# Recurrent-state layout and update in the mixer stage: per-head state blocks, one outer-product matmul per tile, and the order of the first branch products

A Trainium2 kernel in raw Bass, reviewed for correctness before it was run.

## The reference

~~~python
import jax, jax.numpy as jnp
from jax import lax
import numpy as np
D_MODEL = 1024
BATCH = 1
SEQ = 1024
DEPTH = 1
DEC_BATCH = 1
DEC_SEQ = 64
PAST_LEN = 1024
CHUNK = 64
NORM_EPS = 1e-6
LOG_FLOOR = 1e-30
HG_HEADS = 4
HG_DK = 128
HG_DV = 128
HG_KW = HG_HEADS * HG_DK
HG_W = HG_HEADS * HG_DV
GLA_HEADS = 4
GLA_DK = 64
GLA_DV = 128
GLA_KW = GLA_HEADS * GLA_DK
GLA_W = GLA_HEADS * GLA_DV
GLA_GATE_RANK = 16
GLA_GATE_NORM = 16.0
IN_SPLITS = (HG_KW, HG_KW, HG_W, HG_W, GLA_KW, GLA_KW, GLA_W, GLA_W, GLA_GATE_RANK, D_MODEL, D_MODEL)
IN_COLS = sum(IN_SPLITS)
N_GROUPS = 4
EXPERTS_PER_GROUP = 8
N_EXPERTS = N_GROUPS * EXPERTS_PER_GROUP
TOPK_IN_GROUP = 2
D_EXPERT = 512
MOE_BLOCK = 128
kernel_name = 'hybrid_hgrn2_gla_hmoe_stream_step'
def rms_norm(x, g):
    xf = x.astype(jnp.float32)
    y = xf * lax.rsqrt(jnp.mean(xf * xf, axis=-1, keepdims=True) + NORM_EPS)
    return (y * g.astype(jnp.float32)).astype(x.dtype)
def gated_head_norm(o, g, gate):
    o = o.astype(jnp.float32)
    o = o * lax.rsqrt(jnp.mean(o * o, axis=-1, keepdims=True) + NORM_EPS) * g.astype(jnp.float32)
    return o * jax.nn.silu(gate.astype(jnp.float32))
def chunked_gated_linear_attention(q, k, v, log_a, s0):
    B, L, H, dk = q.shape
    dv = v.shape[-1]
    C = min(CHUNK, L)
    n = L // C
    def to_chunks(t):
        return t.astype(jnp.float32).reshape(B, n, C, H, t.shape[-1]).transpose(1, 0, 3, 2, 4)
    causal = jnp.tril(jnp.ones((C, C), dtype=bool))[:, :, None]
    causal_f = causal.astype(jnp.float32)
    def step(S, inp):
        qc, kc, vc, gc = inp
        b = jnp.cumsum(gc, axis=2)
        o_inter = jnp.einsum('bhtk,bhkv->bhtv', qc * jnp.exp(b), S)
        diff = b[:, :, :, None, :] - b[:, :, None, :, :]
        decay = jnp.exp(jnp.where(causal, diff, 0.0)) * causal_f
        scores = jnp.einsum('bhtk,bhsk,bhtsk->bhts', qc, kc, decay)
        o = o_inter + jnp.einsum('bhts,bhsv->bhtv', scores, vc)
        b_last = b[:, :, -1, :]
        S = jnp.exp(b_last)[..., None] * S + jnp.einsum(
            'bhsk,bhsv->bhkv', kc * jnp.exp(b_last[:, :, None, :] - b), vc)
        return S, o
    S, o = lax.scan(step, s0.astype(jnp.float32),
                    (to_chunks(q), to_chunks(k), to_chunks(v), to_chunks(log_a)))
    o = o.transpose(1, 0, 3, 2, 4).reshape(B, L, H, dv)
    return o, S
def token_mixer(h, s_hg, s_gla, lb, w_in, hg_onorm, w_gk2, b_gk, gla_onorm, w_br_a, w_br_b, w_out):
    B, L, _ = h.shape
    split_at = np.cumsum(IN_SPLITS)[:-1].tolist()
    hq, hf, hi, hog, gq, gk, gv, gog, glr, ga, gb = jnp.split(h @ w_in, split_at, axis=-1)
    def heads(t, n_h):
        return t.reshape(B, L, n_h, -1)
    z = heads(hf, HG_HEADS).astype(jnp.float32)
    lbh = lb.reshape(HG_HEADS, HG_DK)
    f = lbh + (1.0 - lbh) * jax.nn.sigmoid(z)
    log_f = jnp.log(jnp.maximum(f, LOG_FLOOR))
    k_hg = (1.0 - lbh) * jax.nn.sigmoid(-z)
    q_hg = jax.nn.silu(heads(hq, HG_HEADS).astype(jnp.float32)) * (HG_DK ** -0.5)
    o_hg, s_hg_new = chunked_gated_linear_attention(q_hg, k_hg, heads(hi, HG_HEADS), log_f, s_hg)
    o_hg = gated_head_norm(o_hg, hg_onorm, heads(hog, HG_HEADS)).reshape(B, L, HG_W).astype(h.dtype)
    log_g = jax.nn.log_sigmoid((glr @ w_gk2 + b_gk).astype(jnp.float32)) / GLA_GATE_NORM
    q_gla = heads(gq, GLA_HEADS).astype(jnp.float32) * (GLA_DK ** -0.5)
    o_gla, s_gla_new = chunked_gated_linear_attention(
        q_gla, heads(gk, GLA_HEADS), heads(gv, GLA_HEADS), heads(log_g, GLA_HEADS), s_gla)
    o_gla = gated_head_norm(o_gla, gla_onorm, heads(gog, GLA_HEADS)).reshape(B, L, GLA_W).astype(h.dtype)
    merged = jax.nn.sigmoid(ga) * (o_hg @ w_br_a) + jax.nn.sigmoid(gb) * (o_gla @ w_br_b)
    return merged @ w_out, s_hg_new.astype(s_hg.dtype), s_gla_new.astype(s_gla.dtype)
def routed_experts(xf, eid, wts, w_gate, w_up, w_down):
    T, D = xf.shape
    A = T * TOPK_IN_GROUP
    flat_e = eid.reshape(A).astype(jnp.int32)
    order = jnp.argsort(flat_e)
    sorted_e = flat_e[order]
    counts = jnp.zeros((N_EXPERTS,), jnp.int32).at[flat_e].add(1)
    starts = jnp.cumsum(counts) - counts
    padded = (counts + MOE_BLOCK - 1) // MOE_BLOCK * MOE_BLOCK
    pad_end = jnp.cumsum(padded)
    pad_start = pad_end - padded
    dest = pad_start[sorted_e] + jnp.arange(A, dtype=jnp.int32) - starts[sorted_e]
    n_blocks = -(-A // MOE_BLOCK) + N_EXPERTS
    buf = jnp.zeros((n_blocks * MOE_BLOCK, D), xf.dtype).at[dest].set(xf[order // TOPK_IN_GROUP])
    block_e = jnp.minimum(
        jnp.searchsorted(pad_end, jnp.arange(n_blocks, dtype=jnp.int32) * MOE_BLOCK, side='right'),
        N_EXPERTS - 1)
    def expert_block(args):
        xb, e = args
        return (jax.nn.silu(xb @ w_gate[e]) * (xb @ w_up[e])) @ w_down[e]
    yb = lax.map(expert_block, (buf.reshape(n_blocks, MOE_BLOCK, D), block_e)).reshape(-1, D)
    y_assign = jnp.zeros((A, D), yb.dtype).at[order].set(yb[dest])
    return jnp.einsum('tkd,tk->td', y_assign.reshape(T, TOPK_IN_GROUP, D), wts.astype(yb.dtype))
def hierarchical_moe(h, w_rg, b_rg, w_re, b_re, w_e_gate, w_e_up, w_e_down):
    B, L, D = h.shape
    xf = h.reshape(B * L, D)
    p_group = jax.nn.softmax((xf @ w_rg + b_rg).astype(jnp.float32), axis=-1)
    gp, gi = lax.top_k(p_group, 1)
    le = (xf @ w_re + b_re).astype(jnp.float32).reshape(-1, N_GROUPS, EXPERTS_PER_GROUP)
    le_sel = jnp.take_along_axis(le, gi[:, :, None], axis=1)[:, 0]
    ve, ie = lax.top_k(jax.nn.softmax(le_sel, axis=-1), TOPK_IN_GROUP)
    wts = gp * ve / jnp.sum(ve, axis=-1, keepdims=True)
    eid = gi * EXPERTS_PER_GROUP + ie
    y = routed_experts(xf, eid, wts, w_e_gate, w_e_up, w_e_down)
    return y.reshape(B, L, D).astype(h.dtype)
def run_trunk(x, c, s_hg_all, s_gla_all, lbs, w_ada, b_ada, norm_mix, norm_ffn, w_in, hg_onorm,
              w_gk2, b_gk, gla_onorm, w_br_a, w_br_b, w_out, w_rg, b_rg, w_re, b_re,
              w_e_gate, w_e_up, w_e_down, norm_final):
    new_hg, new_gla = [], []
    for l in range(DEPTH):
        mod = jax.nn.silu(c) @ w_ada[l] + b_ada[l]
        sh1, sc1, g1, sh2, sc2, g2 = jnp.split(mod[:, None, :], 6, axis=-1)
        h = rms_norm(x, norm_mix[l]) * (1.0 + sc1) + sh1
        m, s_hg, s_gla = token_mixer(h, s_hg_all[l], s_gla_all[l], lbs[l], w_in[l], hg_onorm[l],
                                     w_gk2[l], b_gk[l], gla_onorm[l], w_br_a[l], w_br_b[l], w_out[l])
        x = x + g1 * m
        h = rms_norm(x, norm_ffn[l]) * (1.0 + sc2) + sh2
        x = x + g2 * hierarchical_moe(h, w_rg[l], b_rg[l], w_re[l], b_re[l],
                                      w_e_gate[l], w_e_up[l], w_e_down[l])
        new_hg.append(s_hg)
        new_gla.append(s_gla)
    return rms_norm(x, norm_final), jnp.stack(new_hg), jnp.stack(new_gla)
def setup_inputs(seed: int = 0) -> dict:
    key = jax.random.key(seed)
    ks = jax.random.split(key, 32)
    f32 = jnp.float32
    def nrm(k, shape, scale):
        return jax.random.normal(k, shape, f32) * scale
    D = D_MODEL
    return {
        'x_prompt': nrm(ks[0], (BATCH, SEQ, D), 1.0),
        'x_sample': nrm(ks[1], (DEC_BATCH, DEC_SEQ, D), 1.0),
        'c_prompt': nrm(ks[2], (BATCH, D), 1.0),
        'c_sample': nrm(ks[3], (DEC_BATCH, D), 1.0),
        'state_hgrn': nrm(ks[4], (DEPTH, DEC_BATCH, HG_HEADS, HG_DK, HG_DV), 0.5),
        'state_gla': nrm(ks[5], (DEPTH, DEC_BATCH, GLA_HEADS, GLA_DK, GLA_DV), 2.0),
        'w_ada': nrm(ks[6], (DEPTH, D, 6 * D), 0.5 * D ** -0.5),
        'b_ada': nrm(ks[7], (DEPTH, 6 * D), 0.02),
        'norm_mix': 1.0 + nrm(ks[8], (DEPTH, D), 0.02),
        'norm_ffn': 1.0 + nrm(ks[9], (DEPTH, D), 0.02),
        'w_in': nrm(ks[10], (DEPTH, D, IN_COLS), D ** -0.5),
        'hg_lb': nrm(ks[11], (DEPTH, HG_KW), 0.5),
        'hg_onorm': 1.0 + nrm(ks[12], (DEPTH, HG_DV), 0.02),
        'w_gk2': nrm(ks[13], (DEPTH, GLA_GATE_RANK, GLA_KW), GLA_GATE_RANK ** -0.5),
        'b_gk': nrm(ks[14], (DEPTH, GLA_KW), 0.1),
        'gla_onorm': 1.0 + nrm(ks[15], (DEPTH, GLA_DV), 0.02),
        'w_br_a': nrm(ks[16], (DEPTH, HG_W, D), HG_W ** -0.5),
        'w_br_b': nrm(ks[17], (DEPTH, GLA_W, D), GLA_W ** -0.5),
        'w_out': nrm(ks[18], (DEPTH, D, D), D ** -0.5),
        'w_rg': nrm(ks[19], (DEPTH, D, N_GROUPS), D ** -0.5),
        'b_rg': nrm(ks[20], (DEPTH, N_GROUPS), 0.01),
        'w_re': nrm(ks[21], (DEPTH, D, N_EXPERTS), D ** -0.5),
        'b_re': nrm(ks[22], (DEPTH, N_EXPERTS), 0.01),
        'w_e_gate': nrm(ks[23], (DEPTH, N_EXPERTS, D, D_EXPERT), D ** -0.5),
        'w_e_up': nrm(ks[24], (DEPTH, N_EXPERTS, D, D_EXPERT), D ** -0.5),
        'w_e_down': nrm(ks[25], (DEPTH, N_EXPERTS, D_EXPERT, D), D_EXPERT ** -0.5),
        'norm_final': 1.0 + nrm(ks[26], (D,), 0.02),
    }
def reference(x_prompt, x_sample, c_prompt, c_sample, state_hgrn, state_gla, w_ada, b_ada, norm_mix,
              norm_ffn, w_in, hg_lb, hg_onorm, w_gk2, b_gk, gla_onorm, w_br_a, w_br_b, w_out, w_rg, b_rg,
              w_re, b_re, w_e_gate, w_e_up, w_e_down, norm_final):
    sm = jax.nn.softmax(hg_lb.astype(jnp.float32), axis=0)
    lbs = jnp.clip(jnp.cumsum(sm, axis=0) - sm[0], 0.0, 1.0)
    weights = (w_ada, b_ada, norm_mix, norm_ffn, w_in, hg_onorm, w_gk2, b_gk, gla_onorm, w_br_a, w_br_b,
               w_out, w_rg, b_rg, w_re, b_re, w_e_gate, w_e_up, w_e_down, norm_final)
    bp = x_prompt.shape[0]
    s_hg0 = jnp.zeros((DEPTH, bp, HG_HEADS, HG_DK, HG_DV), x_prompt.dtype)
    s_gla0 = jnp.zeros((DEPTH, bp, GLA_HEADS, GLA_DK, GLA_DV), x_prompt.dtype)
    y_prompt, hg_prompt, gla_prompt = run_trunk(x_prompt, c_prompt, s_hg0, s_gla0, lbs, *weights)
    y_sample, hg_sample, gla_sample = run_trunk(x_sample, c_sample, state_hgrn, state_gla, lbs, *weights)
    return (y_prompt, y_sample, hg_prompt, gla_prompt, hg_sample, gla_sample)
_drawn_inputs = setup_inputs
def setup_inputs(seed=0):
    import zlib
    import numpy as np
    out = dict(_drawn_inputs(seed))
    spreads = {}
    factors = {'state_hgrn': 8.0,
     'norm_ffn': 5.388,
     'hg_onorm': 8.0,
     'gla_onorm': 8.0,
     'b_rg': 8.0,
     'b_re': 8.0,
     'norm_final': 2.776}
    for name, (base, spread) in spreads.items():
        noise = np.random.default_rng([zlib.crc32(name.encode()), seed]).standard_normal(out[name].shape)
        drawn = base * np.exp(spread * noise) if base else spread * noise
        out[name] = __import__('jax').numpy.asarray(drawn.astype(out[name].dtype))
    for name, factor in factors.items():
        out[name] = (out[name] * factor).astype(out[name].dtype)
    return out
~~~

## The kernel before

This version passed the check below.

Parts that the change does not touch are left out, as marked.

~~~python
from contextlib import ExitStack
from dataclasses import dataclass
from typing import Callable
import numpy as np
import concourse.bass as bass
from concourse import mybir
F32 = mybir.dt.float32
F32R = mybir.dt.float32r
BF16 = mybir.dt.bfloat16
I32 = mybir.dt.int32
U32 = mybir.dt.uint32
ALU = mybir.AluOpType
ACT = mybir.ActivationFunctionType
AX = mybir.AxisListType
P = 128
D = 1024
KD = D // P
T_PROMPT = 1024
T_SAMPLE = 64
T = T_PROMPT + T_SAMPLE
NT = T_PROMPT // P
TILES = [(i * P, P) for i in range(NT)] + [(T_PROMPT, T_SAMPLE)]
COLS = [(0, 364), (364, 364), (728, 360)]
DV = 128
HG_HEADS, HG_DK = 4, 128
GLA_HEADS, GLA_DK, RANK = 4, 64, 16
IN_COLS = 5648
Q_HG, Z_HG, V_HG, G_HG, Q_GLA, K_GLA, V_GLA, G_GLA, LR, GATE_A, GATE_B = (
    0, 512, 1024, 1536, 2048, 2304, 2560, 3072, 3584, 3600, 4624)
EPS = 1e-6
LOG_FLOOR = float(np.log(np.float32(1e-30)))
HALVES = (64, 32, 16, 8, 4, 2, 1)
NL = len(HALVES)
SB, NSB = 32, NL - 1
START = 20
MERGED_AT = 229344 - 8 * KD * T
# ... lines 37 to 47 left out
class Stage:
# ... lines 49 to 55 left out
    def sb(self, name, shape, dtype=F32, side="left"):
        self.starts[name] = -(-self.nc.sbuf_base // 32) * 32
        return self.ctx.enter_context(self.nc.sbuf_tensor(f"{self.name}_{name}", shape, dtype, side=side))
# ... lines 59 to 64 left out
    def psum(self, name, shape, dtype=F32):
        return self.ctx.enter_context(self.nc.psum_tensor(f"{self.name}_psum_{name}", shape, dtype))
    def sem(self, name):
        s = self.nc.alloc_semaphore(f"{self.name}_{name}")
        self.sems.append(s)
        return s
    def soft_sem(self, name):
        s = self.nc.alloc_semaphore(f"{self.name}_{name}")
# ... lines 73 to 106 left out
def condition(nc, a, s, h, h_hi, h_lo, ident, eps, spaces):
    AC = 512
    FIRST = 2 * D // AC
    GROUPS = [(0, 3), (3, 6), (6, NT + 1)]
    NXN, NHF, HK = 3, 6, KD // 2
    THIRDS = [[(c0, min(c0 + n, T_PROMPT) - c0, 0)] + ([(T_PROMPT, c0 + n - T_PROMPT, 1)] if c0 + n > T_PROMPT else []) for c0, n in COLS]
    PIECES = [(half * HK + k, c) for half in range(2) for c in range(len(COLS)) for k in range(HK)]
    TILES_OF = [-(-(c0 + n) // P) for c0, n in COLS]
# ... lines 115 to 129 left out
    ORDER = [0, 2, 1, 3]
# ... lines 131 to 250 left out
    def newton(dve, i):
        V = nc.vector
# ... lines 253 to 286 left out
    def prepare(dve):
        V = nc.vector
# ... lines 289 to 378 left out
def mixers(nc, a, h, h_hi, h_lo, m_hi, m_lo, merged, ident, mod_d, mix_d, gate_d, outs, consts, ahead):
    UNITS = [("gla", 0), ("gla", 1), ("hg", 0), ("hg", 1), ("hg", 2), ("hg", 3)]
    NU, NC = len(UNITS), len(COLS)
    SUB = [2 if kind == "gla" else 1 for kind, _ in UNITS]
    NS = [(NT + 1) * n for n in SUB]
    HG = [kind == "hg" for kind, _ in UNITS]
    NX = [4 if kind == "gla" else 2 for kind, _ in UNITS]
    AX_ = [2 if kind == "gla" else 1 for kind, _ in UNITS]
    def total(per, u):
        return sum(per[:u])
    N_HG = [total([int(x) for x in HG], u) for u in range(NU + 1)]
    J0, H0, G0 = ([total(per, u) for u in range(NU + 1)] for per in (NS, SUB, NX))
    N_GLA = [u - N_HG[u] for u in range(NU + 1)]
# ... lines 392 to 426 left out
    with Stage(nc, "x") as s:
        ones, mean, filled_in = s.sb("ones", [P, P]), s.sb("mean", [P, P]), s.sem("filled_in")
        w = s.sb("w", [P, 2, KD, P])
        w_hi, w_lo = s.sb("w_hi", [P, 2, KD, P], F32R), s.sb("w_lo", [P, 2, KD, P], F32R)
        x = [s.sb(f"x{i}", [P, T]) for i in range(2)]
        t1, tg = s.sb("t1", [P, T]), s.sb("tg", [P, T])
        v0, g0 = s.sb("v0", [P, T]), s.sb("g0", [P, T])
        eb_last = s.sb("eb_last", [P, 2, NT + 1])
        tok = s.sb("tok", [P, 2, 3, P])
        diag, near, sc = s.sb("diag", [P, 2, SB, NSB]), s.sb("near", [P, 2, SB]), s.sb("sc", [P, 2, P])
        s.sb("under_rows", [P, 448])
        state = s.sb("state", [P, 4, DV])
        lr_w, lr = s.sb("lr_w", [P, KD, RANK]), s.sb("lr", [2 * RANK, T])
        lr_both = s.sb("lr_both", [P, KD, 2 * RANK], F32R)
        gk2, b_gk = s.sb("gk2", [2 * RANK, 2 * P]), s.sb("b_gk", [P, 2])
        assert nc.sbuf_base <= MERGED_AT
        k = [s.sb(f"k{i}", [P, T]) for i in range(2)]
        q, b, ke, qe = s.sb("q", [P, T]), s.sb("b", [P, T]), s.sb("ke", [P, T]), s.sb("qe", [P, T])
        v, g = [v0, s.sb("v1", [P, T])], [g0, s.sb("g1", [P, T])]
        lev = s.sb("lev", [P, NL, T])
        s.sb("rest", [P, 64])
# ... lines 448 to 493 left out
        LATE_FIRST, LATE_CHUNKS = 2 * D // 512, {3: (0, 3), 4: (3, 6), 5: (6, 8)}
# ... lines 495 to 498 left out
                late_at.setdefault(points[len(points) * i_ // (4 * (jb - ja))], []).append(p)
        w_cols = a["w_in"].rearrange("l (k p) c -> p (l k) c", p=P)
        w_branch = [a[name].rearrange("l (k p) c -> p (l k) c", p=P) for name in ("w_br_a", "w_br_b")]
        w_out = a["w_out"].rearrange("l (k p) c -> p (l k) c", p=P)
        NB, LAST, MIX_ROWS = KD // 2, HG_HEADS - 1, [4, 5, 6, 7, 0, 1, 2]
        bank_a, bank_b = [p_sc[:, 0], p_sc[:, 1], p_o[:, 1]], [p_proj[:, 0], p_proj[:, 1], p_o[:, 0]]
        starts = {kind: a[name].rearrange("l b h k v -> (l b h k) v") for kind, name in (("hg", "state_hgrn"), ("gla", "state_gla"))}
        def kept(u, name):
            return (place[(u, name), NC - 1] + 1)
        def out_landed(u, sub):
            return 16 * (sum(1 for n in SUB[:u] if n > sub))
        @block.sync
        def _(sp):
            cond.loads(sp)
            col = column(*loads[0])
            sp.dma_start(w[:, 0], w_cols[:, :, col:col + P]).then_inc(w_in[0], 16)
            cond.last_rows(sp)
            cond.more_loads(sp)
            sp.dma_start(lr_w[:, :, :], w_cols[:, :, LR:LR + RANK]).then_inc(lr_in, 16)
            for part in range(2):
                sp.dma_start(gk2[part * RANK:(part + 1) * RANK, :], a["w_gk2"][0]).then_inc(lr_in, 16)
            sp.dma_start(b_gk[:, :], a["b_gk"].rearrange("l (u p) -> p (l u)", p=P), allow_slow_non_contiguous=True).then_inc(lr_in, 16)
            for n, (u, name) in list(enumerate(loads))[1:]:
                col = column(u, name)
# ... lines 523 to 539 left out
            def branch_weights(i):
                n = len(loads) + i
                sp.wait_ge(w_lo_done, n - 1)
                for half in range(2):
                    sp.dma_start(w[:, n % 2, half * NB:(half + 1) * NB], w_branch[half][:, :, i * P:(i + 1) * P]).then_inc(w_in[n % 2], 16)
            def gate_rows(i):
                for half in range(2):
# ... lines 547 to 552 left out
            gate_rows(0)
            sp.wait_ge(late_kept, len(LATE_CHUNKS))
            for r in range(4):
                sp.dma_start(mod_rows[:, LATE_FIRST:, r, :], late_mod[32 * r:32 * r + 2]).then_inc(late_out, 16)
            sp.wait_ge(proj_done, len(order))
            sp.wait_ge(o_out[0], out_landed(NU - 1, 0))
            for n, row in enumerate(MIX_ROWS):
                sp.dma_start(land[:, row, :], mix_d[row]).then_inc(land_in[n // NB], 16)
            branch_weights(2)
            sp.wait_ge(last_scaled, NC)
            sp.wait_ge(x_dve, G0[NU])
            gate_rows(1)
            sp.wait_ge(gate_out[1], 16 * (G0[NU] // 2))
            gate_rows(2)
            for i in range(3, KD):
                branch_weights(i)
                sp.wait_ge(piece_done, (i - 1) * NC)
                gate_rows(i)
                if i == 3:
                    sp.wait_ge(o_kept, J0[NU])
                    sp.wait_ge(state_ready, NU * (NT + 1))
                    sp.wait_ge(state_out, 16 * (2 * NU))
                if i >= 4:
                    sp.dma_start(ahead["w"][:, i - 4, :], w_out[:, i - 4, :]).then_inc(ahead["w_in"][i - 4], 16)
            for k_ in range(2):
                sp.wait_ge(ahead["lo_done"], k_ + 1)
                sp.dma_start(ahead["w"][:, k_, :], w_out[:, 4 + k_, :]).then_inc(ahead["w_in"][k_], 16)
            sp.wait_ge(late_out, 64)
        @block.gpsimd
        def _(pool):
            cond.set_up(pool)
# ... lines 584 to 599 left out
            def branch_high(i):
                n = len(loads) + i
                pool.wait_ge(w_in[n % 2], 16 * (len(loads) // 2 + 2 * (i // 2 + 1)))
                if i < 2:
                    pool.wait_ge(proj_done, place[loads[n - 2], NC - 1] + 1)
# ... lines 605 to 609 left out
            for n, row in enumerate(MIX_ROWS):
                pool.wait_ge(land_in[n // NB], 16 * NB if n < NB else 16 * (len(MIX_ROWS) - NB))
                nc.gpsimd.tensor_copy(h_hi[:, row, :], land[:, row, :]).then_inc(mix_hi_done, 1)
            for i in range(2, KD):
                branch_high(i)
        @block.tensor
        def _(pe):
            def project(u, name, c):
# ... lines 618 to 620 left out
                if name == "logit":
                    i = UNITS[u][1]
                    nc.tensor.matmul(p_proj[:, e % 2, 0:n], gk2[:, i * P:(i + 1) * P], lr[:, c0:c0 + n],
                                     start=True, stop=True).then_inc(proj_done, 1)
                    return
                i = load_no[u, name]
# ... lines 627 to 632 left out
            def late_ada(u, name, c):
                for p in late_at.get((u, name, c), ()):
# ... lines 635 to 637 left out
                    if p == 4 * LATE_CHUNKS[u][0]:
                        pe.wait_ge(state_ready, u * (NT + 1))
                    for i in range(2):
                        for r in range(4):
# ... lines 642 to 669 left out
                m.then_inc(sc_done, 1)
            def outputs(u, j):
                i, sub = divmod(j, SUB[u])
                t0, n = TILES[i]
                ch = slice(sub * (P // SUB[u]), (sub + 1) * (P // SUB[u]))
                po = p_o[:, j % 2, 0:n]
                vt = tok[:, i % 2, 1 + sub, :]
                if sub == 0:
                    reach(pe, tok_kept, u * (NT + 1) + i + 1)
                    if i == 0:
                        reach(pe, state_zero, u + 1)
                    if i == NT:
                        reach(pe, state_in, 16 * (u + 1))
                    reach(pe, state_ready, u * (NT + 1) + i)
                reach(pe, o_kept, J0[u] + j - 1)
                reach(pe, sc_ready, J0[u] + j + 1)
                nc.tensor.matmul(po, state[ch, i % 2 if i < NT else 2, :], qe[ch, t0:t0 + n], start=True, stop=False)
                rows = slice(0, P if SUB[u] == 2 else n)
                nc.tensor.matmul(po, vt[rows, :], sc[rows, j % 2, 0:n], start=False, stop=True).then_inc(o_done, 1)
                nc.tensor.matmul(p_u[ch, 0:DV], tok[0:n, i % 2, 0, ch], vt[0:n, :], start=True, stop=True).then_inc(u_done, 1)
            def mean_square(u, sub, c):
                c0, n = COLS[c]
                reach(pe, o_sq, H0[u] + sub + 1)
                reach(pe, rstd_ln, (H0[u] + sub) * NC + c)
                nc.tensor.matmul(p_tok[:, 0:n], mean[:, :], t1[:, c0:c0 + n], start=True, stop=True).then_inc(ms_done, 1)
            def last_square(c):
                c0, n = COLS[c]
                u = NU - 1
                pe.wait_ge(o_sq, H0[u] + 1)
                if c == 1:
                    pe.wait_ge(state_ready, NU * (NT + 1))
                if c == 2:
                    pe.wait_ge(rstd_ln, H0[u] * NC + 1)
                nc.tensor.matmul((p_u if c == 1 else p_tok)[:, 0:n], mean[:, :], t1[:, c0:c0 + n], start=True, stop=True).then_inc(ms_done, 1)
            def branch_product(i, row, c, out, start, stop):
                c0, n = COLS[c]
                slot = (len(loads) + i) % 2
                return split_matmul(nc, out[:, 0:n], (w_hi[:, slot, row, :], w_lo[:, slot, row, :]),
                                    (h_hi[:, row, c0:c0 + n], h_lo[:, row, c0:c0 + n]), start, stop)
            def branch_b(i, c):
                pe.wait_ge(w_lo_done, len(loads) + i + 1)
                if i:
                    pe.wait_ge(b_gated, (i - 1) * NC + c + 1)
                elif c < 2:
                    pe.wait_ge(proj_kept, len(order))
                else:
                    pe.wait_ge(o_kept, J0[NU])
                for row in range(NB, KD):
                    if i == 0 and c == 0:
                        pe.wait_ge(mix_lo_done, row - NB + 1)
                    m = branch_product(i, row, c, bank_b[c], row == NB, row == KD - 1)
                m.then_inc(b_done_m, 1)
            def branch_a(i, c, rows):
                if i:
                    pe.wait_ge(a_gated, (i - 1) * NC + c + 1)
                elif c < 2:
                    pe.wait_ge(sc_ready, J0[NU])
                for row in rows:
                    if i == 0 and c == 0 and row != LAST:
                        pe.wait_ge(mix_lo_done, NB + row + 1)
                    if i == 0 and row == LAST:
                        pe.wait_ge(last_lo, c + 1)
# ... lines 732 to 734 left out
            def first_block(half, c):
                c0, n = COLS[c]
                out = p_proj[:, c, 0:n] if c < 2 else p_sc[:, 0, 0:n]
                for i in range(NB):
                    k_ = half * NB + i
                    pe.wait_ge(chan_low, (half * NC + c) * NB + i + 1)
                    m = split_matmul(nc, out, (w_hi[:, 0, k_, :], w_lo[:, 0, k_, :]),
                                     (h_hi[:, k_, c0:c0 + n], h_lo[:, k_, c0:c0 + n]), k_ == 0, k_ == KD - 1)
                if half:
                    m.then_inc(proj_done, 1)
            def low_rank(half, c):
                c0, n = COLS[c]
                out = p_sc[0:2 * RANK, 1, 0:n] if c == 0 else p_o[0:2 * RANK, c - 1, 0:n]
                pe.wait_ge(chan_low, (half * NC + c + 1) * NB)
                for k_ in range(half * NB, half * NB + NB):
                    nc.tensor.matmul(out, lr_both[:, k_, :], h_hi[:, k_, c0:c0 + n], start=(k_ == 0), stop=False)
# ... lines 751 to 779 left out
            for u in range(NU):
# ... lines 781 to 796 left out
                reach(pe, rstd_ln, H0[u] * NC)
                turn(u, 0)
                for j in range(NS[u]):
                    if j + 1 < NS[u]:
                        if (j + 1) % SUB[u] == 0:
                            turn(u, (j + 1) // SUB[u])
                        scores(u, j + 1)
                    for (of, name), c in filled(u, j):
                        project(of, name, c)
                    if u + 1 == NU and j + 1 == NS[u]:
                        branch_b(0, 0)
                    outputs(u, j)
            branch_b(0, 1)
            last_square(0)
            last_square(1)
            branch_b(0, 2)
            last_square(2)
            for c in range(NC):
                branch_a(0, c, range(LAST))
            for c in range(NC):
                branch_a(0, c, [LAST])
            for i in range(1, KD):
# ... lines 819 to 831 left out
        def _(act):
            nc.scalar.preload_act_table_set("natural_log_exp_and_others")
            def keep(u, name, c):
# ... lines 835 to 848 left out
                if name == "logit":
                    i = UNITS[u][1]
                    nc.scalar.activation(dst[:, c0:c0 + n], bank[:, 0:n], ACT.Identity, bias=b_gk[:, i:i + 1]).then_inc(proj_kept, 1)
                elif name == "q" and not HG[u]:
                    nc.scalar.activation(dst[:, c0:c0 + n], bank[:, 0:n], ACT.Copy, scale=float(GLA_DK) ** -0.5).then_inc(proj_kept, 1)
                else:
                    nc.scalar.activation(dst[:, c0:c0 + n], bank[:, 0:n], ACT.Copy).then_inc(proj_kept, 1)
            def xi_of(u, name):
                return G0[u] + int(name[1])
            def log_one_plus_part(part, src, dst, sem, n0):
                if part == 0:
                    nc.scalar.activation(dst[:, :], src[:, :], ACT.Abs).then_inc(sem, 1)
                if part == 1:
                    reach(act, sem, n0 + 1)
                    nc.scalar.activation(dst[:, :], dst[:, :], ACT.Exp, scale=-1.0).then_inc(sem, 1)
                if part == 2:
                    reach(act, sem, n0 + 2)
                    nc.scalar.activation(dst[:, :], dst[:, :], ACT.Ln, bias=1.0).then_inc(sem, 1)
            def log_one_plus(src, dst, sem, n0):
                for part in range(3):
                    log_one_plus_part(part, src, dst, sem, n0)
# ... lines 870 to 881 left out
            def query_exp(u):
                reach(act, q_dve, 2 * N_HG[u] + 1)
                nc.scalar.activation(qe[:, :], qe[:, :], ACT.Exp).then_inc(q_act, 1)
            def level(u, l):
                end = T_PROMPT if HALVES[l] == 64 else T
                reach(act, lev_diff, 2 * (u * NL + l) + 2)
                nc.scalar.activation(lev[:, l, 0:end], lev[:, l, 0:end], ACT.Exp).then_inc(lev_exp, 1)
            def ends(u):
                reach(act, ke_diff, 2 * u + 2)
                nc.scalar.activation(ke[:, :], ke[:, :], ACT.Exp).then_inc(ke_exp, 1)
                if HG[u]:
                    reach(act, q_dve, 2 * N_HG[u] + 2)
                nc.scalar.activation(qe[:, :], b[:, :], ACT.Exp).then_inc(eb_done, 1)
                nc.scalar.activation(eb_last[:, u % 2, 0:NT], b[:, P - 1:T_PROMPT:P], ACT.Exp).then_inc(eb_done, 1)
                nc.scalar.activation(eb_last[:, u % 2, NT:NT + 1], b[:, T - 1:T], ACT.Exp).then_inc(eb_done, 1)
            def temp_free(u, xs, gs):
                reach(act, x_dve, G0[u] + xs)
# ... lines 899 to 925 left out
                nc.scalar.activation(tg[:, :], tg[:, :], ACT.Exp).then_inc(g_act, 1)
            def keep_output(u, j):
                i, sub = divmod(j, SUB[u])
                t0, n = TILES[i]
                reach(act, o_done, J0[u] + j + 1)
                nc.scalar.activation(v[sub][:, t0:t0 + n], p_o[:, j % 2, 0:n], ACT.Copy).then_inc(o_kept, 1)
            def keep_tok(u, i):
                t0, n = TILES[i]
                reach(act, tok_turned, u * (NT + 1) + i + 1)
                reach(act, u_done, J0[u] + (i - 1) * SUB[u])
                nc.scalar.activation(tok[0:n, i % 2, 0:1 + SUB[u], :], p_tok[0:n, 0:(1 + SUB[u]) * P].rearrange("p (a c) -> p a c", c=P),
                                     ACT.Copy).then_inc(tok_kept, 1)
            def square(u, sub):
                reach(act, o_kept, J0[u + 1])
                reach(act, b_done, (NT + 1) * min(u + 2, NU))
                reach(act, o_scaled, H0[u] + sub)
                nc.scalar.activation(t1[:, :], v[sub][:, :], ACT.Square).then_inc(o_sq, 1)
            def rstd_part(u, sub, c):
                c0, n = COLS[c]
# ... lines 945 to 947 left out
                reach(act, rstd_ln, (H0[u] + sub + 1) * NC)
                nc.scalar.activation(t1[:, :], t1[:, :], ACT.Exp, scale=-0.5).then_inc(rstd_done, 1)
            def output_out(u, sub):
                kind, i = UNITS[u]
                reach(act, o_ready, H0[u] + sub + 1)
                act.dma_start(mix_d[i if HG[u] else HG_HEADS + 2 * i + sub], v[sub][:, :]).then_inc(o_out[sub], 16)
            def states_out(u):
                kind, i = UNITS[u]
                prompt, sample = outs[kind]
                for dst, slot, last in ((prompt, 0, NT), (sample, 3, NT + 1)):
                    reach(act, state_ready, u * (NT + 1) + last)
                    act.dma_start(dst[i * P:(i + 1) * P, :], state[:, slot, :]).then_inc(state_out, 16)
            cond.normalise(act)
            keep(0, "k", 0)
            keep(0, "k", 1)
            for c, (c0, n) in enumerate(COLS):
                reach(act, lr_done, c + 1)
                low = p_sc[0:2 * RANK, 1, 0:n] if c == 0 else p_o[0:2 * RANK, c - 1, 0:n]
                nc.scalar.activation(lr[:, c0:c0 + n], low, ACT.Copy).then_inc(lr_kept, 1)
                if c == 0:
                    keep(0, "k", 2)
# ... lines 969 to 973 left out
            for u in range(NU):
# ... lines 975 to 1061 left out
                            rstd_part(u - 1, 1, 2)
                            rstd(u - 1, 1)
                        if name == "x1":
                            gate_x(u, 1)
                        if name == "v0":
                            gate_x_out(u, 1)
                        if name == "g0":
                            gate_g(u, 0)
                reach(act, state_ready, u * (NT + 1))
                act.dma_start(state[:, 2, :], starts[kind][i * P:(i + 1) * P, :]).then_inc(state_in, 16)
                keep_tok(u, 0)
                for j in range(NS[u]):
                    if j:
                        keep_output(u, j - 1)
                    if j + 1 < NS[u] and (j + 1) % SUB[u] == 0:
                        keep_tok(u, (j + 1) // SUB[u])
                    for (of, name), c in filled(u, j):
                        keep(of, name, c)
                    if j < 3:
# ... lines 1081 to 1095 left out
            for c, (c0, n) in enumerate(COLS):
                act.wait_ge(ms_done, H0[u] * NC + c + 1)
                nc.scalar.activation(t1[:, c0:c0 + n], (p_u if c == 1 else p_tok)[:, 0:n], ACT.Ln, bias=eps[:, :]).then_inc(rstd_ln, 1)
                act.wait_ge(rstd_ln, H0[u] * NC + c + 1)
                nc.scalar.activation(t1[:, c0:c0 + n], t1[:, c0:c0 + n], ACT.Exp, scale=-0.5).then_inc(last_exp, 1)
            for c, (c0, n) in enumerate(COLS):
# ... lines 1102 to 1105 left out
            for i in range(KD):
# ... lines 1107 to 1109 left out
                        nc.scalar.activation(m_hi[:, i, c0:c0 + n], merged[:, i, c0:c0 + n], ACT.Copy).then_inc(m_hi_done, 1)
                if i + 1 < KD:
                    act.wait_ge(piece_done, (i + 1) * NC)
                    nc.scalar.activation(m_hi[:, i, :], merged[:, i, :], ACT.Copy).then_inc(m_hi_done, 1)
                if i + 2 == KD:
                    act.wait_ge(w_lo_done, len(loads) + KD)
                    for k_ in range(2):
                        act.wait_ge(ahead["w_in"][k_], 16)
                        nc.scalar.activation(ahead["first"][k_][:, 0, :], ahead["w"][:, k_, :], ACT.Copy).then_inc(ahead["hi_done"], 1)
            reach(act, state_out, 16 * (2 * NU))
        @block.vector
        def _(dve):
            V = nc.vector
            def decay_log(u):
                reach(dve, z_act, 3 * u + 3)
                V.scalar_tensor_tensor(out=t1[:, :], in0=(k[u % 2] if HG[u] else b)[:, :], scalar=0.0, in1=t1[:, :],
                                       op0=ALU.min, op1=ALU.subtract).then_inc(z_dve, 1)
            def decay_bound(u):
                kk = k[u % 2]
# ... lines 1129 to 1171 left out
            def ends(u):
                reach(dve, ke_exp, u + 1)
                V.tensor_tensor(ke[:, :], ke[:, :], k[u % 2][:, :], ALU.mult).then_inc(ends_ready, 1)
                reach(dve, eb_done, 3 * u + 3)
                V.tensor_tensor(qe[:, :], qe[:, :], q[:, :], ALU.mult).then_inc(ends_ready, 1)
            def gate_x(u, n_):
                xi = G0[u] + n_
# ... lines 1179 to 1196 left out
            def mask(u, j):
# ... lines 1198 to 1206 left out
                V.tensor_tensor(sc[0:n, j % 2, 0:n].rearrange("p (b t) -> p b t", t=SB),
                                near[0:n, j % 2].unsqueeze(1).broadcast_to([n, n // SB, SB]),
                                consts["blocks"][0:n, 0:n // SB].unsqueeze(2).broadcast_to([n, n // SB, SB]), ALU.mult).then_inc(sc_spread, 1)
                reach(dve, sc_spread, J0[u] + j + 1)
                V.tensor_tensor(sc[0:n, j % 2, 0:n], sc[0:n, j % 2, 0:n], p_far[0:n, j % 2, 0:n], ALU.add).then_inc(sc_ready, 1)
            def advance(u, j):
                i, sub = divmod(j, SUB[u])
                if sub != SUB[u] - 1:
                    return
                of, to = (i % 2, (i + 1) % 2) if i < NT else (2, 3)
                reach(dve, u_done, J0[u] + j + 1)
                reach(dve, state_ready, u * (NT + 1) + i)
                if i == NT:
                    reach(dve, state_in, 16 * (u + 1))
                V.scalar_tensor_tensor(out=state[:, to, :], in0=state[:, of, :], scalar=eb_last[:, u % 2, i:i + 1],
                                       in1=p_u[:, 0:DV], op0=ALU.mult, op1=ALU.add).then_inc(state_ready, 1)
            low_no = 0
            def next_low():
                nonlocal low_no
                n = low_no
                if n == len(loads) + KD:
                    return
                reach(dve, w_hi_done, n + 1)
                V.tensor_tensor(w_lo[:, n % 2], w[:, n % 2], w_hi[:, n % 2].bitcast(F32), ALU.subtract).then_inc(w_lo_done, 1)
                low_no += 1
            def mix_low(n):
                row = MIX_ROWS[n]
                dve.wait_ge(mix_hi_done, n + 1)
                V.tensor_tensor(h_lo[:, row, :], land[:, row, :], h_hi[:, row, :].bitcast(F32), ALU.subtract).then_inc(mix_lo_done, 1)
            def last_output(c):
# ... lines 1237 to 1239 left out
                dve.wait_ge(last_exp, c + 1)
                dve.wait_ge(o_kept, J0[NU])
                V.tensor_tensor(part, part, t1[:, c0:c0 + n], ALU.mult).then_inc(last_scaled, 1)
                dve.wait_ge(last_scaled, c + 1)
                dve.wait_ge(g_dve, 2 * H0[u] + 2)
                V.scalar_tensor_tensor(out=part, in0=part, scalar=consts["onorm_hg"][:, 0:1], in1=g[0][:, c0:c0 + n],
                                       op0=ALU.mult, op1=ALU.mult).then_inc(last_ready, 1)
# ... lines 1247 to 1279 left out
            dve.wait_ge(squares, NT + 1)
            next_low()
            dve.wait_ge(filled_in, 2)
            dve.wait_ge(consts_in, 48)
            dve.wait_ge(turned_act, NT + 1)
            dve.wait_ge(turned_dve, NT + 1)
            dve.wait_ge(lr_kept, 1)
            dve.wait_ge(proj_kept, kept(0, "k"))
            V.memset(p_far, 0.0).then_inc(far_zero, 1)
            decay_log(0)
            decay_bound(0)
            decay_sum(0)
            for u in range(NU):
                two = bool(u) and SUB[u - 1] == 2
                reach(dve, b_done, (NT + 1) * (u + 1))
                reach(dve, sc_done, J0[u])
                reach(dve, u_done, J0[u])
                for l in range(NL):
                    level_diff(u, l)
                    if l == 2:
                        next_low()
                    if l == 3:
                        ends_diff(u)
                if HG[u]:
                    reach(dve, k_exp, N_HG[u] + 1)
                else:
# ... lines 1306 to 1337 left out
                    next_low()
                    gate_x(u, 1)
                    next_low()
                    next_low()
                    next_low()
                    gate_g(u, 0)
                    gate_g_scale(u, 0)
                else:
                    next_low()
                reach(dve, state_out, 16 * (2 * u))
                V.memset(state[:, 0, :], 0.0).then_inc(state_zero, 1)
                if u in LATE_CHUNKS:
                    keep_late(u)
                mask(u, 0)
                for j in range(NS[u]):
                    if j + 1 < NS[u]:
                        mask(u, j + 1)
                    advance(u, j)
                    for (of, name), c in filled(u, j - 1) if j else []:
                        if c == 0 and name != "logit":
# ... lines 1358 to 1360 left out
                    if j == 5:
                        gate_g_scale(u, SUB[u] - 1)
                    if u + 1 < NU:
                        if j == filled_by(u, first(u + 1)[0]) + 3:
                            decay_log(u + 1)
                        if j == filled_by(u, first(u + 1)[0]) + 4:
                            decay_bound(u + 1)
                    if not HG[u] and j == filled_by(u, "x2") + 3:
                        gate_x(u, 2)
                    if u + 1 == NU and NB <= j < 2 * NB:
                        mix_low(j - NB)
                if u + 1 < NU:
                    decay_sum(u + 1)
            for n in range(NB, len(MIX_ROWS)):
                mix_low(n)
            last_output(0)
            last_output(1)
            last_low(0)
            last_output(2)
            last_low(1)
            last_low(2)
            next_low()
            gate_x(NU - 1, NX[NU - 1] - 1)
# ... lines 1384 to 1422 left out
def out_router(nc, a, mod_d, x2_d, h2_d, m_hi, m_lo, ident, consts, route, early, ahead):
    NTT = NT + 1
    eid, pos, wts, m_all = route["eid"], route["pos"], route["wts"], route["m_all"]
    with Stage(nc, "o") as s:
# ... lines 1427 to 1444 left out
        BATCHES = [(0, 6), (6, NTT)]
# ... lines 1446 to 1476 left out
        def sync(sp):
            sp.dma_start(h2[:, 0, 0:P], a["shapes"][:, NMASK + P + 4 * (NT + 1):]).then_inc(tri_in, 16)
            ROW_ORDER, PARTS = [(g, i) for g in range(2) for i in range(3)], (2, 4, 3)
# ... lines 1480 to 1482 left out
            def mod_rows(g, i):
                sp.dma_start(rows[g, i][:, :], mod_d[g:g + 1, PARTS[i] * D:(PARTS[i] + 1) * D].partition_broadcast(P)).then_inc(rows_in, 16)
            sp.dma_start(rows[0, 0][:, :], mod_d[0:1, PARTS[0] * D:(PARTS[0] + 1) * D].partition_broadcast(P)).then_inc(gate_in, 16)
            for k in range(6, KD):
                reach(sp, w_lo_done, k - 3)
# ... lines 1488 to 1567 left out
        def vector(dve):
            V = nc.vector
# ... lines 1570 to 1578 left out
            def residual(t):
                n, g = TILES[t][1], int(t == NT)
                reach(dve, m_done, t + 1)
                if t >= 2:
                    reach(dve, x2_out[t % 2], 16 * (t // 2))
                V.tensor_tensor(x2[0:n, t % 2, :], p_m[0:n, t % 2, :], rows[g, 0][0:n, :], ALU.mult).then_inc(m_gated, 1)
                reach(dve, m_gated, t + 1)
                reach(dve, x_in[t % 2], 16 * (t // 2 + 1))
                V.tensor_tensor(x2[0:n, t % 2, :], x2[0:n, t % 2, :], x[0:n, t % 2, :], ALU.add).then_inc(x2_ready, 1)
            def norm(t):
# ... lines 1589 to 1599 left out
                reach(dve, h2_scaled, t + 1)
                V.tensor_tensor(h2[0:n, t % 2, :], h2[0:n, t % 2, :], rows[g, 2][0:n, :], ALU.add).then_inc(h2_ready, 1)
                if t == 0:
                    scale_rows(1)
# ... lines 1604 to 1806 left out
NE = 32
F = 512
CAP = 128
RING = 8
NOVER = 2 * T // (CAP + 1)
NSLOT = NE * CAP + NOVER * P
EMPTY = 8192
# ... lines 1814 to 1826 left out
def experts(nc, a, mod_d, x2_d, outs, consts, route, table_d, h2_d, y_d, ident, early, router):
    N, KF, HALF = CAP, F // P, 512
    order = weight_order()
    place = {m: i for i, m in enumerate(order)}
    with Stage(nc, "e") as s:
# ... lines 1832 to 1843 left out
        NTT = NT + 1
        NK = 2 * NTT
# ... lines 1846 to 1869 left out
        FIRST, COUNT = NE * CAP, NOVER
# ... lines 1871 to 1886 left out
        GROUPS = [(0, 3), (3, 6), (6, 8), (8, NTT)]
# ... lines 1888 to 1890 left out
        ALONE = 2
# ... lines 1892 to 1913 left out
        def _(sp):
# ... lines 1915 to 1931 left out
            with sp.If(n > 0):
# ... lines 1933 to 1935 left out
                sp.dma_start(v_tbl[:, :], table_d[FIRST:FIRST + N * COUNT, :].rearrange("(e p) o -> p (e o)", p=N),
                             allow_slow_non_contiguous=True).then_inc(v_tbl_in, 16)
                with sp.Fori(0, n) as e:
                    who = sp.value_load(route["owner"][0:1, bass.ds(e, 1)], min_val=0, max_val=NE - 1)
                    for dst, view, sem, free in zip((v_wg, v_wu, v_wd), views, v_w_in, (v_g_done, v_u_done, v_y_done)):
                        sp.wait_ge(free, after(e))
                        hold(sp, v)
                        sp.dma_start(dst[:, :, :], view[:, bass.ds(who, 1)].rearrange("p e k f -> p (e k) f")).then_inc(sem, 16)
            sp.wait_ge(combined, 1)
            for t in range(NTT):
                t0, n = TILES[t]
                sp.dma_start(ys[0:n, t], y_rows[t0:t0 + n]).then_inc(y_in[t], 16)
            for t in range(NTT):
                t0, n = TILES[t]
                dst = outs[0][0, t0:t0 + n, :] if t < NT else outs[1][0]
                sp.wait_ge(out_ready, t + 1)
                sp.dma_start(dst, ys[0:n, t, 0, :]).then_inc(out_done, 16)
            sp.wait_ge(out_done, 16 * NTT)
        @block.gpsimd
        def _(pool):
            router.gpsimd(pool)
            def gather(e):
                if e >= 2:
                    reach(pool, x_turned, e)
                nc.gpsimd.indirect_dma_start(out=xg[:, e % 2, :], out_offset=None, in_=h2_d,
                                             in_offset=bass.IndirectOffsetOnAxis(ap=src[:, e:e + 1], axis=0),
                                             bounds_check=T - 1, oob_is_err=False).then_inc(x_in[e % 2], 16)
            def scatter(e):
                reach(pool, y_kept, e + 1)
# ... lines 1965 to 1989 left out
            LISTED = 8
# ... lines 1991 to 2137 left out
        def _(dve):
            V = nc.vector
# ... lines 2140 to 2375 left out
INPUTS = ["x_prompt", "x_sample", "c_prompt", "c_sample", "state_hgrn", "state_gla", "w_ada", "b_ada", "norm_mix",
# ... lines 2377 to 2389 left out
NMASK = NSB * SB + P // SB
def program(nc, a, outs, scratch):
    with Stage(nc, "all") as s:
# ... lines 2393 to 2400 left out
        NTT = NT + 1
# ... lines 2402 to 2434 left out
OUTPUTS = [(1, T_PROMPT, D), (1, T_SAMPLE, D), (1, 1, HG_HEADS, HG_DK, DV), (1, 1, GLA_HEADS, GLA_DK, DV),
           (1, 1, HG_HEADS, HG_DK, DV), (1, 1, GLA_HEADS, GLA_DK, DV)]
SCRATCH = {"mod": ((2, 6 * D), F32), "mix": ((8, P, T), F32), "gate": ((16, P, T), F32), "x2": ((T, D), F32), "h2": ((T, D), F32),
           "y": ((2 * T, D), F32), "table": ((NSLOT, 1), I32)}
def kernel(**inputs):
# ... lines 2440 to 2443 left out
    for name, x in [(n, inputs[n]) for n in INPUTS] + [("shapes", shape_constants())]:
        x = np.ascontiguousarray(x)
        arrays[f"in_{name}"] = x
        a[name] = nc.dram_tensor(f"in_{name}", x.shape, mybir.dt.from_np(x.dtype), kind="ExternalInput").ap()
    outs = [nc.dram_tensor(f"out_{i}", shape, F32, kind="ExternalOutput").ap() for i, shape in enumerate(OUTPUTS)]
    scratch = {n: nc.dram_tensor(f"scratch_{n}", shape, dtype).ap() for n, (shape, dtype) in SCRATCH.items()}
# ... lines 2450 to 2453 left out
~~~

## The change

The two GLA heads that share 128 partitions each get their own column block of `state`, with zeros in the other head's rows. The inter-chunk product can then contract over all 128 rows, and one matmul per tile makes both heads' state increments. The product with the zero start state is skipped on the first prompt tile, and the sample's result goes into slot 1 in place of a fourth slot. The low parts of the mixed rows and the first branch product move behind the last unit's tile loop, so they no longer sit inside the recurrence.

~~~diff
--- before.py
+++ after.py
@@ -433,10 +433,10 @@
         v0, g0 = s.sb("v0", [P, T]), s.sb("g0", [P, T])
         eb_last = s.sb("eb_last", [P, 2, NT + 1])
         tok = s.sb("tok", [P, 2, 3, P])
         diag, near, sc = s.sb("diag", [P, 2, SB, NSB]), s.sb("near", [P, 2, SB]), s.sb("sc", [P, 2, P])
-        s.sb("under_rows", [P, 448])
-        state = s.sb("state", [P, 4, DV])
+        s.sb("under_rows", [P, 192])
+        state = s.sb("state", [P, 3, 2, DV])
         lr_w, lr = s.sb("lr_w", [P, KD, RANK]), s.sb("lr", [2 * RANK, T])
         lr_both = s.sb("lr_both", [P, KD, 2 * RANK], F32R)
         gk2, b_gk = s.sb("gk2", [2 * RANK, 2 * P]), s.sb("b_gk", [P, 2])
         assert nc.sbuf_base <= MERGED_AT
@@ -504,8 +504,10 @@
         bank_a, bank_b = [p_sc[:, 0], p_sc[:, 1], p_o[:, 1]], [p_proj[:, 0], p_proj[:, 1], p_o[:, 0]]
         starts = {kind: a[name].rearrange("l b h k v -> (l b h k) v") for kind, name in (("hg", "state_hgrn"), ("gla", "state_gla"))}
         def kept(u, name):
             return (place[(u, name), NC - 1] + 1)
+        def own_rows(u):
+            return [slice(sub * (P // SUB[u]), (sub + 1) * (P // SUB[u])) for sub in range(SUB[u])]
         def out_landed(u, sub):
             return 16 * (sum(1 for n in SUB[:u] if n > sub))
         @block.sync
         def _(sp):
@@ -570,9 +572,9 @@
                 gate_rows(i)
                 if i == 3:
                     sp.wait_ge(o_kept, J0[NU])
                     sp.wait_ge(state_ready, NU * (NT + 1))
-                    sp.wait_ge(state_out, 16 * (2 * NU))
+                    sp.wait_ge(state_out, 16 * 2 * H0[NU])
                 if i >= 4:
                     sp.dma_start(ahead["w"][:, i - 4, :], w_out[:, i - 4, :]).then_inc(ahead["w_in"][i - 4], 16)
             for k_ in range(2):
                 sp.wait_ge(ahead["lo_done"], k_ + 1)
@@ -675,19 +677,21 @@
                 po = p_o[:, j % 2, 0:n]
                 vt = tok[:, i % 2, 1 + sub, :]
                 if sub == 0:
                     reach(pe, tok_kept, u * (NT + 1) + i + 1)
-                    if i == 0:
-                        reach(pe, state_zero, u + 1)
                     if i == NT:
-                        reach(pe, state_in, 16 * (u + 1))
+                        reach(pe, state_in, 16 * H0[u + 1])
                     reach(pe, state_ready, u * (NT + 1) + i)
                 reach(pe, o_kept, J0[u] + j - 1)
                 reach(pe, sc_ready, J0[u] + j + 1)
-                nc.tensor.matmul(po, state[ch, i % 2 if i < NT else 2, :], qe[ch, t0:t0 + n], start=True, stop=False)
-                rows = slice(0, P if SUB[u] == 2 else n)
-                nc.tensor.matmul(po, vt[rows, :], sc[rows, j % 2, 0:n], start=False, stop=True).then_inc(o_done, 1)
-                nc.tensor.matmul(p_u[ch, 0:DV], tok[0:n, i % 2, 0, ch], vt[0:n, :], start=True, stop=True).then_inc(u_done, 1)
+                if i:
+                    nc.tensor.matmul(po, state[:, i % 2 if i < NT else 2, sub, :], qe[:, t0:t0 + n], start=True, stop=False)
+                rows = slice(0, n)
+                nc.tensor.matmul(po, vt[rows, :], sc[rows, j % 2, 0:n], start=(i == 0), stop=True).then_inc(o_done, 1)
+                if sub == SUB[u] - 1:
+                    nc.tensor.matmul(p_u[:, 0:SUB[u] * DV], tok[0:n, i % 2, 0, :],
+                                     tok[0:n, i % 2, 1:1 + SUB[u], :].rearrange("p a c -> p (a c)"),
+                                     start=True, stop=True).then_inc(u_done, 1)
             def mean_square(u, sub, c):
                 c0, n = COLS[c]
                 reach(pe, o_sq, H0[u] + sub + 1)
                 reach(pe, rstd_ln, (H0[u] + sub) * NC + c)
@@ -802,11 +806,10 @@
                             turn(u, (j + 1) // SUB[u])
                         scores(u, j + 1)
                     for (of, name), c in filled(u, j):
                         project(of, name, c)
-                    if u + 1 == NU and j + 1 == NS[u]:
-                        branch_b(0, 0)
                     outputs(u, j)
+            branch_b(0, 0)
             branch_b(0, 1)
             last_square(0)
             last_square(1)
             branch_b(0, 2)
@@ -931,9 +934,9 @@
                 nc.scalar.activation(v[sub][:, t0:t0 + n], p_o[:, j % 2, 0:n], ACT.Copy).then_inc(o_kept, 1)
             def keep_tok(u, i):
                 t0, n = TILES[i]
                 reach(act, tok_turned, u * (NT + 1) + i + 1)
-                reach(act, u_done, J0[u] + (i - 1) * SUB[u])
+                reach(act, u_done, u * (NT + 1) + i - 1)
                 nc.scalar.activation(tok[0:n, i % 2, 0:1 + SUB[u], :], p_tok[0:n, 0:(1 + SUB[u]) * P].rearrange("p (a c) -> p a c", c=P),
                                      ACT.Copy).then_inc(tok_kept, 1)
             def square(u, sub):
                 reach(act, o_kept, J0[u + 1])
@@ -953,11 +956,12 @@
                 act.dma_start(mix_d[i if HG[u] else HG_HEADS + 2 * i + sub], v[sub][:, :]).then_inc(o_out[sub], 16)
             def states_out(u):
                 kind, i = UNITS[u]
                 prompt, sample = outs[kind]
-                for dst, slot, last in ((prompt, 0, NT), (sample, 3, NT + 1)):
+                for dst, slot, last in ((prompt, 0, NT), (sample, 1, NT + 1)):
                     reach(act, state_ready, u * (NT + 1) + last)
-                    act.dma_start(dst[i * P:(i + 1) * P, :], state[:, slot, :]).then_inc(state_out, 16)
+                    for sub, ch in enumerate(own_rows(u)):
+                        act.dma_start(dst[i * P + ch.start:i * P + ch.stop, :], state[ch, slot, sub, :]).then_inc(state_out, 16)
             cond.normalise(act)
             keep(0, "k", 0)
             keep(0, "k", 1)
             for c, (c0, n) in enumerate(COLS):
@@ -1067,9 +1071,11 @@
                             gate_x_out(u, 1)
                         if name == "g0":
                             gate_g(u, 0)
                 reach(act, state_ready, u * (NT + 1))
-                act.dma_start(state[:, 2, :], starts[kind][i * P:(i + 1) * P, :]).then_inc(state_in, 16)
+                act.wait_ge(state_zero, 1)
+                for sub, ch in enumerate(own_rows(u)):
+                    act.dma_start(state[ch, 2, sub, :], starts[kind][i * P + ch.start:i * P + ch.stop, :]).then_inc(state_in, 16)
                 keep_tok(u, 0)
                 for j in range(NS[u]):
                     if j:
                         keep_output(u, j - 1)
@@ -1115,9 +1121,9 @@
                     act.wait_ge(w_lo_done, len(loads) + KD)
                     for k_ in range(2):
                         act.wait_ge(ahead["w_in"][k_], 16)
                         nc.scalar.activation(ahead["first"][k_][:, 0, :], ahead["w"][:, k_, :], ACT.Copy).then_inc(ahead["hi_done"], 1)
-            reach(act, state_out, 16 * (2 * NU))
+            reach(act, state_out, 16 * 2 * H0[NU])
         @block.vector
         def _(dve):
             V = nc.vector
             def decay_log(u):
@@ -1212,15 +1218,18 @@
             def advance(u, j):
                 i, sub = divmod(j, SUB[u])
                 if sub != SUB[u] - 1:
                     return
-                of, to = (i % 2, (i + 1) % 2) if i < NT else (2, 3)
-                reach(dve, u_done, J0[u] + j + 1)
+                of, to = (i % 2, (i + 1) % 2) if i < NT else (2, 1)
+                reach(dve, u_done, u * (NT + 1) + i + 1)
+                dve.wait_ge(state_zero, u + 1)
                 reach(dve, state_ready, u * (NT + 1) + i)
                 if i == NT:
-                    reach(dve, state_in, 16 * (u + 1))
-                V.scalar_tensor_tensor(out=state[:, to, :], in0=state[:, of, :], scalar=eb_last[:, u % 2, i:i + 1],
-                                       in1=p_u[:, 0:DV], op0=ALU.mult, op1=ALU.add).then_inc(state_ready, 1)
+                    reach(dve, state_in, 16 * H0[u + 1])
+                for s_, ch in enumerate(own_rows(u)):
+                    new = V.scalar_tensor_tensor(out=state[ch, to, s_, :], in0=state[ch, of, s_, :], scalar=eb_last[ch, u % 2, i:i + 1],
+                                                 in1=p_u[ch, s_ * DV:(s_ + 1) * DV], op0=ALU.mult, op1=ALU.add)
+                new.then_inc(state_ready, 1)
             low_no = 0
             def next_low():
                 nonlocal low_no
                 n = low_no
@@ -1285,16 +1294,17 @@
             dve.wait_ge(turned_dve, NT + 1)
             dve.wait_ge(lr_kept, 1)
             dve.wait_ge(proj_kept, kept(0, "k"))
             V.memset(p_far, 0.0).then_inc(far_zero, 1)
+            V.memset(state[:, :, :, :], 0.0).then_inc(state_zero, 1)
             decay_log(0)
             decay_bound(0)
             decay_sum(0)
             for u in range(NU):
                 two = bool(u) and SUB[u - 1] == 2
                 reach(dve, b_done, (NT + 1) * (u + 1))
                 reach(dve, sc_done, J0[u])
-                reach(dve, u_done, J0[u])
+                reach(dve, u_done, u * (NT + 1))
                 for l in range(NL):
                     level_diff(u, l)
                     if l == 2:
                         next_low()
@@ -1343,10 +1353,11 @@
                     gate_g(u, 0)
                     gate_g_scale(u, 0)
                 else:
                     next_low()
-                reach(dve, state_out, 16 * (2 * u))
-                V.memset(state[:, 0, :], 0.0).then_inc(state_zero, 1)
+                if u:
+                    reach(dve, state_out, 16 * 2 * H0[u])
+                    V.memset(state[:, 0, :, :], 0.0).then_inc(state_zero, 1)
                 if u in LATE_CHUNKS:
                     keep_late(u)
                 mask(u, 0)
                 for j in range(NS[u]):
@@ -1366,13 +1377,11 @@
                         if j == filled_by(u, first(u + 1)[0]) + 4:
                             decay_bound(u + 1)
                     if not HG[u] and j == filled_by(u, "x2") + 3:
                         gate_x(u, 2)
-                    if u + 1 == NU and NB <= j < 2 * NB:
-                        mix_low(j - NB)
                 if u + 1 < NU:
                     decay_sum(u + 1)
-            for n in range(NB, len(MIX_ROWS)):
+            for n in range(len(MIX_ROWS)):
                 mix_low(n)
             last_output(0)
             last_output(1)
             last_low(0)
~~~

## The check

The check is the build for the chip, then a run in the instruction-level simulator with its race detector on. The run must end, and the outputs must be finite and agree with the reference within bounds. The ways it can end:

A. it passes
B. a data race: two accesses to the same memory (SBUF, PSUM or DRAM) that nothing orders, a PSUM bank conflict among them
C. a semaphore race: a wait that different increments can meet, or an increment or clear that is not ordered with a wait and can change what the wait sees
D. deadlock or hang: instructions wait on each other for ever, whether the build finds the cycle, the simulator stops, or the run times out
E. NaN or inf turns up in an output or on the way
F. wrong values: finite, but they differ from the reference by more than the check allows
G. a read of memory that was never written or still holds another tile's data, or an access out of bounds
H. the build refuses the kernel: no space, an operand or instruction that the hardware rules do not allow, or a check of the builder such as low-precision accumulation
I. the chip stops the program with an error

## The review, before the run

**SBUF placement.** Before, `under_rows` and `state` took 448 + 512 = 960 floats. Now they take 192 + 768 = 960. Everything from `lr_w` on keeps its address, and the `MERGED_AT` assertion is unaffected. `state` starts 256 floats lower, over former padding.

What `under_rows` lies beneath is not shown. Counting from `x0`, the buffers before it fill 8024 floats, so eight 1024-float rows would end at 8192, inside the 192 kept. Even if the overlay reached `state`, the whole-tile memset follows waits on `squares`, `turned_act` and `turned_dve` at NT + 1. The later `ahead["w"]` loads wait for `o_kept`, `state_ready` and all of `state_out`.

**Uninitialised and stale rows.** The PE now reads `state[:, slot, sub, :]` over all 128 rows. For GLA the other head's rows must be zero in slots 0, 1 and 2.
- `V.memset(state[:, :, :, :], 0.0)` writes them once. Advances and DMAs touch only `own_rows`, and HG units, which fill all rows of sub 0, come after both GLA units.
- `act.wait_ge(state_zero, 1)` keeps the sample load behind the memset.
- `qe` is exp of a non-positive sum times q, so zero times it is zero.

**Slots.** Tile 7 writes slot 0 and tile 8 goes from 2 to 1. Slot 1 was last read by the PE at tile 7, before the tile-8 matmul whose `u_done` the advance awaits. The next unit's memset of slot 0 and its first write of slot 1 both follow `reach(dve, state_out, 16 * 2 * H0[u])`. Reloading slot 2 follows `state_ready` at `u * (NT + 1)`.

**Counts.**
- `u_done`: 9 per unit, 54 in all. Advance waits for 9u+i+1. `keep_tok` waits for 9u+i-1, which is tile i-2 of the same slot. At i=0 that alone is one short, but the preceding `state_ready` wait covers it.
- `state_in`: H0[NU] = 8 DMAs. Waits are 16·H0[u+1], the full total so far.
- `state_out`: 16 DMAs. The wait of 16·2·8 matches on sync and ACT.
- `state_zero`: one early increment plus one for each u ≥ 1, so `u + 1` is met.

No later unit's DMA can add to a count before the earlier total is reached.

**PE and PSUM.** At i = 0 the only matmul into `po` has `start=(i == 0)`. Later tiles open with the state product and accumulate. For the sample, K=128 followed by K=64 is what HG already did.

`p_u[:, 0:256]` fits one bank, and `last_square` already used 364 columns of it. DVE takes only diagonal blocks. The next write to `p_u` follows `state_ready`. The removed PE wait on `state_zero` also ordered earlier DVE work, including `qe`; `sc_ready` from `mask(u, 0)` comes later in DVE order and replaces it.

**DVE operands.** Each update has state, scalar, `p_u` and output starting at the same partition, 0 or 64, and one PSUM input. This is legal under the one-PSUM-input limit in the Trainium skill's "PSUM — Partial Sum Buffer".

**Moved work.** DVE finishes the last advance, then runs seven `mix_low`, then `last_output(0)`. The PE finishes the outputs, then runs `branch_b(0, 0)`, which needs `mix_lo_done` up to 4, then `last_square`. GpSimd's high parts depend on `land_in`, not on these. There is no cycle. `p_proj` reuse still waits for `proj_kept`, and `p_o[:, 0]` for `o_kept`.

**DMA shapes.** GLA rows i·128+[0:64] and [64:128] are heads 2i and 2i+1, matching `sub`.

**Least trusted place.** In `advance`, only the second of two GLA updates carries `new.then_inc(state_ready, 1)`. The first update's write and its `p_u` read are released only by in-order completion on VectorE. The skill's PSUM page calls that queue strict FIFO, and the two touch disjoint rows, so this should hold. A smaller risk is a hidden wait on `u_done` still in J0 units, which would hang.

Chances: A 0.78, B 0.08, C 0.02, D 0.04, E 0.01, F 0.03, G 0.02, H 0.02, I 0.00.

Forecast: A

## The result

The version passed the check. It also gave the right result on a Trainium2 chip.

## Which parts matter

Each of these was run through the same check:

- the change without its part at lines 574 to 689 (from `sp.wait_ge(state_out, 16 * (2 * NU))`) of the kernel before: was refused by the build ("AssertionError: matmul output partition dimension mismatch: expected 256 (lhsT free dimension), but got 128 /   line 2425, in program: mixers(nc, a, h, h_hi, h_lo, m_hi, m_lo, merged, ident, scratch["mod"], scratch["mix"], scratch["gate"], rows, consts, /   line 617, in mixers: @block.tensor")
- the change without its part at lines 957 to 1119 (from `for dst, slot, last in ((prompt, 0, NT), (sample, 3, NT + 1)):`) of the kernel before: was refused by the build ("AssertionError: in_.size() = 16384, out.size() = 32768 in_.shape = (128, 128), out.shape = (128, 2, 128) /   line 2456, in kernel: program(nc, a, outs, scratch) /   line 2424, in program: mixers(nc, a, h, h_hi, h_lo, m_hi, m_lo, merged, ident, scratch["mod"], scratch["mix"], scratch["gate"], rows, consts,")
- the change without its part at lines 1216 to 1289 (from `of, to = (i % 2, (i + 1) % 2) if i < NT else (2, 3)`) of the kernel before: was refused by the build ("AssertionError: scalar_tensor_tensor free size mismatch: AP[0] has 256 elements per partition, AP[2] has 128 elements per partition /   line 2423, in program: mixers(nc, a, h, h_hi, h_lo, m_hi, m_lo, merged, ident, scratch["mod"], scratch["mix"], scratch["gate"], rows, consts, /   line 1126, in mixers: @block.vector")

## Why

The run passed with the race detector on, and the chip result was right. The three runs with a part left out show that the parts are tied by shape. An old PE read spans 256 columns instead of 128 ("expected 256 (lhsT free dimension), but got 128"). An old sample load fills `(128, 2, 128)` from `(128, 128)`. An old update pairs 256 elements with 128. All three stopped in the build, so none tested a wait, a count or the zero blocks. Those rest on the code and the one passing run.

**Zero blocks.** The state product now contracts over all 128 rows, so each GLA block needs zeros in the other head's rows. `V.memset(state[:, :, :, :], 0.0)` supplies them in all three slots. `advance` and the sample load then touch only `own_rows`. `act.wait_ge(state_zero, 1)` keeps the load behind the memset, and the PE reads a slot only after `state_ready` or `state_in`. Copying a whole `p_u` block into `state` would have mixed the heads into wrong values; clearing slot 0 alone would have left rows in the others that nothing had written through `state` when the GLA units read them (not run).

**First tile.** `if i:` drops the product with the zero state, and `start=(i == 0)` lets the next matmul open the group. With `start=False` kept there, tile 0 would have added to old sums wherever the written-bits of `p_o` were still set (not run).

**u_done.** It now counts one per tile: 9 per unit, 54 in all. `keep_tok` waits for u·9+i−1, which from i = 2 on is tile i−2, the last user of the same `tok` slot. The old formula at u=0, i=3 gives 4, the increment of tile 3 itself. In code order ACT waits for it before writing tile 3's `tok`. The PE issues it only after `reach(pe, tok_kept, u * (NT + 1) + i + 1)`, which is 4 and needs that same `tok` copy. The two would hang (not run).

**state_out and slots.** A GLA unit issues four output DMAs and an HG unit two, so 16 in all; `16 * 2 * H0[NU]` is 256. The old 192 could have let the last waits pass with transfers still in flight (not run). The sample result goes to slot 1. Tile 7's read of slot 1 is earlier in PE order than the `u_done` of tile 8 that the writing `advance` awaits. The next unit's Vector writes to slots 0 and 1 follow `reach(dve, state_out, 16 * 2 * H0[u])`.

**Moved work.** `mix_low` now stands after the DVE tile loop, so behind the last `advance`, which waits for `u_done` 54. `outputs` of the last tile issues that. Had `branch_b(0, 0)` stayed ahead of this `outputs`, the PE would have waited on `mix_lo_done` while DVE waited on the PE. Moving `mix_low` behind the loop therefore forces `branch_b(0, 0)` behind it too; the reverse does not follow (not run separately).

**Two updates, one increment.** Only the second GLA update carries `new.then_inc(state_ready, 1)`. The first is earlier in DVE order and touches disjoint rows. The pass accepts this; no run isolates it.

The evidence does not settle what `under_rows` lies beneath, nor how much room its smaller size leaves.

## On a chip

A simulator pass leaves open whether the first GLA update has fully landed when the second one raises `state_ready`; the single chip result was right. By the model in the Trainium skill's "VectorE: DVE Perf Modes", an instruction that starts in another quadrant than the one before it waits for earlier Vector work to finish. The code starts the updates at partitions 0 and 64, so the second should be held.

## The review in hindsight

The forecast was right. What decided it was recounting the semaphores whose unit changed: `u_done` per tile, `state_out` and `state_in` per head. The check that zeros reach all three slots before any reader mattered as much. The review also saw that the `keep_tok` wait at i=0 is one short on its own, and found the `state_ready` wait that covers it.

One argument was thinner than it looked. For the two updates in `advance` the review relied on strict FIFO order. Queue order alone does not say when the earlier write has landed; the Vector engine's documented hazards show that the next instruction can read before it has, though not that the next can finish before it. A further support on the chip is that the second update starts in a different quadrant and should be held.

The remark "There is no cycle" on the moved work was correct, but it did not spell out that moving `mix_low` forces `branch_b(0, 0)` to move as well. The `under_rows` arithmetic was a guess about an overlay that is left out above; the pass found no fault there but does not confirm the guess.

## What to carry to other kernels

When a change alters how many increments a loop trip makes, recompute every wait on that semaphore with real numbers, on every engine, at the first, an early and the last trip. When a matmul is widened over rows that hold another head's data, check that every slot it can read has been zeroed there and that later writes stay inside their own rows. When work moves past a loop on one engine, look for its consumer on the others and check that the consumer no longer stands before something the loop itself waits for.
